# A change to a kernel

A Trainium2 kernel in Tile. Each change is traced through the code before it is run; then its result is given, and at the end why.

## The inputs

From the reference program:

~~~python
D_MODEL = 1024
BATCH = 1
SEQ = 1024
DEPTH = 1
CHUNK = 64
NORM_EPS = 1e-6
BRANCH_WIDTH = D_MODEL // 2
N_BRANCH = 3
GLA_HEADS = 4
GLA_DK = BRANCH_WIDTH // GLA_HEADS
GLA_DV = BRANCH_WIDTH // GLA_HEADS
GLA_RANK = 16
GLA_GATE_NORM = 16.0
S5_GROUP_CH = 16
S5_GROUPS = BRANCH_WIDTH // S5_GROUP_CH
S5_STATE = 64
S5_WIDTH = S5_GROUPS * S5_GROUP_CH
ML_HEADS = 4
ML_DH = BRANCH_WIDTH // ML_HEADS
ML_CONV = 4
D_FF = 2816
FFN_CONV = 3
GLA_QK = GLA_HEADS * GLA_DK
GLA_V = GLA_HEADS * GLA_DV
ML_W = ML_HEADS * ML_DH
IN_SPLITS = (GLA_QK, GLA_QK, GLA_V, GLA_RANK, GLA_V, S5_WIDTH,
             ML_W, ML_W, ML_W, ML_HEADS, ML_HEADS, ML_W, N_BRANCH * D_MODEL)
D_IN = sum(IN_SPLITS)
SPLIT_POINTS = tuple(int(v) for v in np.cumsum(IN_SPLITS)[:-1])
kernel_name = "hybrid_gla_s5_mlstm_convffn"
~~~

The reference program's inputs, by name, type and shape:

~~~text
x: float32 [1, 1024, 1024]
norm_mix_pre: float32 [1, 1024]
norm_mix_post: float32 [1, 1024]
norm_ffn_pre: float32 [1, 1024]
norm_ffn_post: float32 [1, 1024]
w_in: float32 [1, 1024, 7704]
gla_w_gk: float32 [1, 16, 512]
gla_b_gk: float32 [1, 512]
gla_norm: float32 [1, 128]
gla_w_proj: float32 [1, 512, 1024]
s5_a_re: float32 [1, 32, 64]
s5_a_im: float32 [1, 32, 64]
s5_log_dt: float32 [1, 32]
s5_b_re: float32 [1, 32, 64, 16]
s5_b_im: float32 [1, 32, 64, 16]
s5_c_re: float32 [1, 32, 16, 64]
s5_c_im: float32 [1, 32, 16, 64]
s5_d: float32 [1, 32, 16]
s5_w_glu: float32 [1, 512, 512]
s5_b_glu: float32 [1, 512]
s5_w_proj: float32 [1, 512, 1024]
ml_conv_w: float32 [1, 4, 1024]
ml_conv_b: float32 [1, 1024]
ml_b_i: float32 [1, 4]
ml_b_f: float32 [1, 4]
ml_w_proj: float32 [1, 512, 1024]
w_out: float32 [1, 1024, 1024]
ffn_w_up: float32 [1, 1024, 2816]
ffn_w_gate: float32 [1, 1024, 2816]
ffn_conv_w: float32 [1, 3, 2816]
ffn_conv_b: float32 [1, 2816]
ffn_w_down: float32 [1, 2816, 1024]
~~~

## The kernel

This version passes the check below. Parts that the changes do not touch are left out, as marked.

~~~python
import math
from contextlib import ExitStack
import concourse.bass as bass
import concourse.tile as tile
from concourse import mybir
from concourse._compat import with_exitstack
from concourse.masks import make_identity
F32 = mybir.dt.float32
F32R = mybir.dt.float32r
I32 = mybir.dt.int32
AF = mybir.ActivationFunctionType
ALU = mybir.AluOpType
AX = mybir.AxisListType
PSUM = bass.MemoryType.PSUM
DRAM = bass.MemoryType.DRAM
S = 1024
D = 1024
W = 512
RAW = 1
H = 4
DH = 128
DFF = 2816
NF = DFF // 128
EPS = 1e-6
C_Q, C_K, C_V, C_LR, C_R, C_SU = 0, 512, 1024, 1536, 1552, 2064
C_MQ, C_MK, C_MV, C_MI, C_MF, C_MO, C_G = 2576, 3088, 3600, 4112, 4116, 4120, 4632
@with_exitstack
def hybrid_layer(ctx: ExitStack, tc: tile.TileContext, a, out, dbg=None):
    nc = tc.nc
    pe, dve, act, pool, sync = nc.tensor, nc.vector, nc.scalar, nc.gpsimd, nc.sync
    const = ctx.enter_context(tc.tile_pool(name="const", bufs=1))
    wpool = ctx.enter_context(tc.tile_pool(name="w", bufs=2))
    small = ctx.enter_context(tc.tile_pool(name="small", bufs=4))
    ps2 = ctx.enter_context(tc.tile_pool(name="ps2", bufs=2, space=PSUM))
    ps1 = ctx.enter_context(tc.tile_pool(name="ps1", bufs=1, space=PSUM))
    dram = ctx.enter_context(tc.tile_pool(name="dram", bufs=1, space=DRAM))
    def big():
        return ps2.tile([128, 2, 512], F32, tag="z", name="z")
    def bank(shape):
        return ps1.tile(shape, F32, tag="m", name="m", bufs=3)
    def bank2(shape):
        return ps1.tile(shape, F32, tag="q", name="q", bufs=1)
    ident = const.tile([128, 128], F32, name="ident")
    make_identity(nc, ident)
    neghalf = const.tile([128, 8], F32, name="neghalf")
    pool.memset(neghalf, -0.5)
    pow_ins = []
    def rstd_of(ssq, n, width):
        r = small.tile([128, n], F32, tag="rstd", name="rstd")
        pool.tensor_scalar(r, ssq, 1.0 / width, EPS, op0=ALU.mult, op1=ALU.add)
        pow_ins.append(pool.tensor_tensor(r, r, neghalf[:, 0:n], op=ALU.pow))
        return r
    def after(first, then):
        tc.add_manual_dep(first.ins, then.ins.name,
                          mybir.DependencyInfo(mybir.DependencyClass.NoSync, mybir.DependencyReason.DATA),
                          reason="order")
    def split(hi, lo, src):
        act.copy(hi, src)
        dve.tensor_tensor(lo, src, hi.bitcast(F32), op=ALU.subtract)
    def load_w(srcs, rows, cols, step=0):
        raw = wpool.tile([128, rows, cols], F32, tag="raw", name="raw", bufs=RAW)
        hi = wpool.tile([128, rows, cols], F32R, tag="hi", name="hi")
        lo = wpool.tile([128, rows, cols], F32R, tag="lo", name="lo")
        for dst, src in srcs(raw):
            sync.dma_start(dst, src)
        for k in range(0, rows, step or rows):
            ks = slice(k, k + (step or rows))
            split(hi[:, ks, :], lo[:, ks, :], raw[:, ks, :])
        return hi, lo
    def col_tiles(w, cols):
        n = len(cols)
        return load_w(
            lambda raw: [
                (raw[:, :, i * 128:(i + 1) * 128],
                 w[:, c:c + 128].rearrange("(k p) c -> p k c", p=128))
                for i, c in enumerate(cols)
            ],
            w.shape[0] // 128, n * 128)
    def wide_tile(w, c0, n):
        return load_w(lambda raw: [(raw, w[:, c0:c0 + n].rearrange("(k p) c -> p k c", p=128))],
                      w.shape[0] // 128, n)
    def chan_major(wt, i, xh, xl, split_n=False):
        hi, lo = wt
        nk = hi.shape[1]
        ps = big()
        c = slice(i * 128, (i + 1) * 128)
        for ns in (((0,), (1,)) if split_n else ((0, 1),)):
            for k in range(nk):
                for p, (l, r) in enumerate(((hi, xh), (hi, xl), (lo, xh))):
                    for n in ns:
                        pe.matmul(ps[:, n, :], l[:, k, c], r(k, n),
                                  start=(k == 0 and p == 0), stop=(k == nk - 1 and p == 2))
        return ps
    def flat(ps):
        return ps.rearrange("p a b -> p (a b)")
    v_dram = [dram.tile([8, 128, W], F32, name=f"v{b}") for b in range(2)]
    su_dram = dram.tile([8, 128, W], F32, name="su")
    y_dram = [dram.tile([128, S], F32, name=f"y{j}") for j in range(4)]
    mg_dram = [dram.tile([128, S], F32, name=f"mg{j}") for j in range(8)]
    o_dram = [[dram.tile([128, S], F32, name=f"o{b}_{j}") for j in range(H)] for b in range(3)]
    x1_dram = [dram.tile([128, D], F32, name=f"x1_{i}") for i in range(8)]
    phase1 = ExitStack()
    up = phase1.enter_context(tc.tile_pool(name="u", bufs=1))
    uh = up.tile([128, 8, S], F32R, name="uh")
    ul = up.tile([128, 8, S], F32R, name="ul")
    evp = phase1.enter_context(tc.tile_pool(name="ev", bufs=2))
    s5p = phase1.enter_context(tc.tile_pool(name="s5", bufs=1))
    mc = phase1.enter_context(tc.tile_pool(name="mc", bufs=1))
    gp = phase1.enter_context(tc.tile_pool(name="g", bufs=14))
    def g(shape, dt=F32):
        return gp.tile(shape, dt, tag="g", name="g")
    def q4(shape):
        return s5p.tile(shape, F32, tag="q4", name="q4", bufs=9)
    def u_hi(k, n):
        return uh[:, k, n * 512:(n + 1) * 512]
    def u_lo(k, n):
        return ul[:, k, n * 512:(n + 1) * 512]
    w_in = a["w_in"][0]
    def transpose_split(src, hi_of, lo_of):
        for hf in range(2):
            ps = bank([128, 4, 128])
            for k in range(4):
                pe.transpose(ps[:, k, :], src[:, (hf * 4 + k) * 128:(hf * 4 + k + 1) * 128], ident)
            act.copy(hi_of(hf), ps)
            dve.tensor_tensor(lo_of(hf), ps, hi_of(hf).bitcast(F32), op=ALU.subtract)
    def tok_mm(wt, i, lhs, put, c0):
        hi, lo = wt
        ps = big()[:, 0, 0:hi.shape[2]]
        for k in range(8):
            for p, (l, r) in enumerate(((uh, hi), (ul, hi), (uh, lo))):
                pe.matmul(ps, lhs(l, k, i), r[:, k, :],
                          start=(k == 0 and p == 0), stop=(k == 7 and p == 2))
        put(i, c0, ps)
    def tok_lhs(l, k, i):
        return l[:, k, i * 128:(i + 1) * 128]
    def su_lhs(l, k, j):
        return l[:, k, j::8]
    def put_dram(dst):
        def put(i, c0, ps):
            n = min(ps.shape[1], W - c0)
            t = evp.tile([128, n], F32, tag="ev", name="ev")
            act.copy(t, ps[:, 0:n])
            sync.dma_start(dst[i, :, c0:c0 + n], t)
            if n < ps.shape[1]:
                act.copy(lif[:, i, :], ps[:, n:])
        return put
    lif = mc.tile([128, 8, 24], F32, name="lif")
    VN = 268
    def load_x(i):
        xt = g([128, D])
        for hf in range(2):
            c = slice(hf * 512, (hf + 1) * 512)
            sync.dma_start(xt[:, c], a["x"][0, i * 128:(i + 1) * 128, c])
        return xt
    ones = mc.tile([128, 128], F32, name="ones")
    pool.memset(ones, 1.0)
    grow = g([1, D])
    sync.dma_start(grow, a["norm_mix_pre"][0:1, :])
    xts = [load_x(0)]
    vw = [load_w(lambda raw: [(raw[:, k:k + 2, :],
                               w_in[k * 128:(k + 2) * 128, C_V:C_V + VN].rearrange("(k p) c -> p k c", p=128))
                              for k in range(0, 8, 2)], 8, VN, 2)]
    xts += [load_x(i) for i in range(1, 3)]
    gain = g([128, D])
    for hf in range(2):
        ps = bank([128, 512])
        pe.matmul(ps, ones[0:1, :], grow[:, hf * 512:(hf + 1) * 512], start=True, stop=True)
        act.copy(gain[:, hf * 512:(hf + 1) * 512], ps)
    for i in range(10):
        if i < 8:
            xt = xts[i]
            xn = g([128, D])
            ssq = small.tile([128, 1], F32, tag="ssq", name="ssq")
            act.activation(xn, xt, AF.Square, accum_out=ssq)
            r = rstd_of(ssq, 1, D)
            dve.scalar_tensor_tensor(out=xn, in0=xt, scalar=r[:, 0:1], in1=gain,
                                     op0=ALU.mult, op1=ALU.mult)
            t = slice(i * 128, (i + 1) * 128)
            transpose_split(xn, lambda hf: uh[:, hf * 4:hf * 4 + 4, t],
                            lambda hf: ul[:, hf * 4:hf * 4 + 4, t])
            if i + 3 < 8:
                xts.append(load_x(i + 3))
            if i == 0:
                vw.append(load_w(lambda raw: [
                    (raw[:, :, 0:260], w_in[:, C_V + VN:C_V + VN + 260].rearrange("(k p) c -> p k c", p=128)),
                    (raw[:, :, 260:268], w_in[:, C_MI:C_MI + 8].rearrange("(k p) c -> p k c", p=128))], 8, VN, 2))
            tok_mm(vw[0], i, tok_lhs, put_dram(v_dram[0]), 0)
        if i >= 2:
            tok_mm(vw[1], i - 2, tok_lhs, put_dram(v_dram[0]), VN)
    triu = mc.tile([128, 128], F32, name="triu")
    pool.affine_select(triu, ones, pattern=[[1, 128]], compare_op=ALU.is_ge, fill=0.0,
                       base=0, channel_multiplier=-1)
    sgn = mc.tile([128, 1], F32, name="sgn")
    pool.memset(sgn[0:64], 1.0)
    pool.memset(sgn[64:128], -1.0)
    sgnpi = mc.tile([128, 1], F32, name="sgnpi")
    twopi = 2.0 * math.pi * (1.0 - 2.0 ** -22)
    pool.memset(sgnpi[0:64], twopi)
    pool.memset(sgnpi[64:128], -twopi)
    rows = g([64, 128])
    pool.memset(rows, 0.0)
    sync.dma_start(rows[0:32], a["ml_conv_w"][0].rearrange("t (j p) -> (t j) p", p=128))
    sync.dma_start(rows[32:40], a["ml_conv_b"][0].rearrange("(j p) -> j p", p=128))
    sync.dma_start(rows[40:44], a["gla_b_gk"][0].rearrange("(j p) -> j p", p=128))
    sync.dma_start(rows[44:48], a["s5_b_glu"][0].rearrange("(j p) -> j p", p=128))
    sync.dma_start(rows[48:49], a["gla_norm"])
    ps = bank([128, 64])
    pe.transpose(ps, rows, ident[0:64, 0:64])
    cols = mc.tile([128, 64], F32, name="cols")
    dve.tensor_copy(cols, ps)
    ngk = mc.tile([128, 4], F32, name="ngk")
    dve.tensor_scalar(ngk, ps[:, 40:44], -1.0, None, op0=ALU.mult)
    half = mc.tile([128, 64], F32, name="half")
    dve.tensor_scalar(half, ps, 0.5, None, op0=ALU.mult)
    frow = g([88, 128])
    sync.dma_start(frow[0:66], a["ffn_conv_w"][0].rearrange("t (j p) -> (t j) p", p=128))
    sync.dma_start(frow[66:88], a["ffn_conv_b"][0].rearrange("(j p) -> j p", p=128))
    ps = bank([128, 88])
    pe.transpose(ps, frow, ident[0:88, 0:88])
    fcol = const.tile([128, 88], F32, name="fcol")
    dve.tensor_copy(fcol, ps)
    cmask = mc.tile([128, S], mybir.dt.bfloat16, name="cmask")
    pool.memset(cmask, 1.0)
    pool.memset(cmask.rearrange("p (c l) -> p c l", l=64)[:, :, 0:1], 0.0)
    pmask = g([128, 128])
    pool.tensor_copy(pmask, triu)
    pool.memset(pmask[0:64, 64:128], 0.0)
    imask = mc.tile([128, 1, 128], I32, name="imask")
    dve.tensor_copy(imask[:, 0, :], pmask)
    scz_t = g([128, 2, 4, 128])
    pool.memset(scz_t, 0.0)
    lrx = g([128, S], F32R)
    pool.memset(lrx.bitcast(F32), 0.0)
    for e in range(2):
        ps = bank([16, 4, 128])
        for q in range(4):
            pe.transpose(ps[:, q, :], lif[:, e * 4 + q, 0:16], ident)
        t = slice(e * 512, (e + 1) * 512)
        z = ps.rearrange("p a b -> p (a b)")
        act.copy(lrx[0:16, t], z)
        act.copy(lrx[64:80, t], z)
        dve.tensor_tensor(lrx[32:48, t], z, lrx[0:16, t].bitcast(F32), op=ALU.subtract)
    wgr = g([128, W])
    pool.memset(wgr, 0.0)
    for o in (0, 32, 64):
        sync.dma_start(wgr[o:o + 16, :], a["gla_w_gk"][0])
    wg = mc.tile([128, W], F32R, name="wg")
    wgl = g([128, W], F32R)
    split(wg, wgl, wgr)
    dve.tensor_copy(wg[64:96, :], wgl[64:96, :].bitcast(F32))
    def gla_gates(h):
        ps = big()
        for n in range(2):
            pe.matmul(ps[:, n, :], wg[:, h * 128:(h + 1) * 128], lrx[:, n * 512:(n + 1) * 512],
                      start=True, stop=True)
        z = flat(ps)
        bias = cols[:, 40 + h:41 + h]
        ax, mn, b = g([128, S]), g([128, S]), g([128, S])
        dve.tensor_scalar(mn, z, bias, 0.0, op0=ALU.add, op1=ALU.min)
        dve.scalar_tensor_tensor(out=ax, in0=mn, scalar=2.0, in1=z, op0=ALU.mult, op1=ALU.subtract)
        act.activation(ax, ax, AF.Exp, bias=ngk[:, h:h + 1])
        act.activation(ax, ax, AF.Ln, bias=1.0)
        dve.tensor_tensor(mn, mn, ax, op=ALU.subtract)
        dve.tensor_tensor_scan(b, cmask, mn, 0.0, op0=ALU.mult, op1=ALU.add)
        b3 = b.rearrange("p (c l) -> p c l", l=64)
        dve.tensor_tensor(mn.rearrange("p (c l) -> p c l", l=64),
                          b3[:, :, 63:64].to_broadcast([128, 16, 64]), b3, op=ALU.subtract)
        act.activation(ax, b, AF.Exp, scale=1.0 / 16)
        dec = small.tile([128, 16], F32, tag="dec", name="dec")
        act.copy(dec, ax[:, 63::64])
        act.activation(b, b, AF.Exp, scale=-1.0 / 16)
        act.activation(mn, mn, AF.Exp, scale=1.0 / 16)
        return ax, b, mn, dec
    def silu2(ps):
        t = g([128, S])
        act.activation(t, flat(ps), AF.Tanh, scale=0.5)
        dve.scalar_tensor_tensor(out=t, in0=t, scalar=1.0, in1=flat(ps), op0=ALU.add, op1=ALU.mult)
        return t
    def gla_inner(h, E, r2):
# ... lines 280 to 282 left out
        kt = g([128, 8, 128])
        for hf in range(2):
            ps = bank([128, 4, 128])
            for q in range(4):
                pr = hf * 4 + q
                pe.transpose(ps[:, q, :], kd[:, pr * 128:(pr + 1) * 128], ident)
            act.copy(kt[:, hf * 4:hf * 4 + 4, :], ps)
        for hf in range(2):
            ps = bank([128, 4, 128])
            for q in range(4):
                t = slice((hf * 4 + q) * 128, (hf * 4 + q + 1) * 128)
                pe.matmul(ps[:, q, :], ki[:, t], qd[:, t], start=True, stop=True)
            dve.copy_predicated(scz_t[:, hf], imask.to_broadcast([128, 4, 128]), ps)
        yield
        st = [g([128, 8, 128]) for _ in range(2)]
        pool.memset(st[0][:, 0, :], 0.0)
        for c in range(15):
# ... lines 300 to 302 left out
            pe.matmul(kv[:, c % 4, :], kt[p0:p0 + 64, pr, :], vt[p0:p0 + 64, pr, :],
                      start=True, stop=True)
            dve.scalar_tensor_tensor(
                out=st[(c + 1) // 8][:, (c + 1) % 8, :], in0=st[c // 8][:, c % 8, :],
                scalar=dec[:, c:c + 1], in1=kv[:, c % 4, :], op0=ALU.mult, op1=ALU.add)
        os_ = [g([128, 2, 4, 128]) for _ in range(2)]
        for hf in range(2):
            pa = bank([128, 4, 128])
            for q in range(4):
                pe.matmul(pa[:, q, :], scz_t[:, hf, q, :], vt[:, hf * 4 + q, :], start=True, stop=True)
            act.copy(os_[hf][:, 0], pa)
        yield
        yield
        for hf in range(2):
            oo, sq = os_[hf][:, 0], os_[hf][:, 1]
            pb = bank([128, 4, 128])
            for q in range(4):
                for e in range(2):
                    c = (hf * 4 + q) * 2 + e
                    pe.matmul(pb[e * 64:(e + 1) * 64, q, :], qd[:, c * 64:(c + 1) * 64],
                              st[c // 8][:, c % 8, :], start=True, stop=True)
            dve.tensor_tensor(oo, oo, pb, op=ALU.add)
            pool.tensor_tensor(sq, oo, oo, op=ALU.mult)
            ssq = small.tile([128, 4], F32, tag="ssq4", name="ssq4")
            dve.tensor_reduce(ssq, sq, axis=AX.X, op=ALU.add)
            rs = rstd_of(ssq, 4, DH)
            dve.tensor_tensor(oo, oo, rs.unsqueeze(2).to_broadcast([128, 4, 128]), op=ALU.mult)
        yield
        for hf in range(2):
            po = bank([128, 4, 128])
            for q in range(4):
                pe.transpose(po[:, q, :], os_[hf][:, 0, q, :], ident)
            t = slice(hf * 512, (hf + 1) * 512)
            dve.scalar_tensor_tensor(out=r2[0][:, t], in0=po.rearrange("p a b -> p (a b)"),
                                     scalar=half[:, 48:49], in1=r2[0][:, t], op0=ALU.mult, op1=ALU.mult)
        sync.dma_start(o_dram[0][h], r2[0])
    bi = mc.tile([128, 4], F32, name="bi")
    sync.dma_start(bi, a["ml_b_i"][0:1, :].broadcast_to([128, 4]))
    bf = mc.tile([128, 4], F32, name="bf")
    sync.dma_start(bf, a["ml_b_f"][0:1, :].broadcast_to([128, 4]))
    def mt(name, shape=(128, 4, 8)):
        return mc.tile(list(shape), F32, name=name)
    def f32c(t):
        return t.rearrange("p h j -> p (h j)")
    c_dram = dram.tile([32, 128], F32, name="c_dram")
    aa, s_in, enm, kwx, scx = mt("aa"), mt("s_in"), mt("enm"), mt("kwx"), mt("scx")
    kscale = 0.25 * DH ** -0.5
    def ml_gates():
        pack = g([128, 1032])
        free = [0]
        def mt(name, shape=(128, 4, 8)):
            n = math.prod(shape[1:])
            t = pack[0:shape[0], free[0]:free[0] + n]
            free[0] += n
            if len(shape) == 2:
                return t
            d = "abc"[:len(shape) - 1]
            return t.rearrange(f"p ({' '.join(d)}) -> p {' '.join(d)}", **{c: m for c, m in zip(d, shape[1:])})
        ig, xf, lf, e1 = mt("ig"), mt("xf"), mt("lf"), mt("e1")
        for dst, b_, o in ((ig, bi, 16), (xf, bf, 20)):
            dve.tensor_tensor(dst.rearrange("p h j -> p j h"), lif[:, :, o:o + 4],
                              b_.unsqueeze(1).to_broadcast([128, 8, 4]), op=ALU.add)
        dve.scalar_tensor_tensor(out=e1, in0=xf, scalar=-1.0, in1=xf, op0=ALU.mult, op1=ALU.max)
        act.activation(e1, e1, AF.Exp, scale=-1.0)
        act.activation(e1, e1, AF.Ln, bias=1.0)
        dve.tensor_scalar(lf, xf, 0.0, None, op0=ALU.min)
        dve.tensor_tensor(lf, lf, e1, op=ALU.subtract)
        yield
        ps = bank([128, 32])
        pe.matmul(ps, triu, f32c(lf), start=True, stop=True)
        bb = mt("bb")
        dve.tensor_copy(f32c(bb), ps)
        dve.tensor_tensor(aa, ig, bb, op=ALU.subtract)
        ps = bank([1, 32])
        pe.matmul(ps, ones[:, 0:1], f32c(lf), start=True, stop=True)
        blr = mt("blr", (1, 4, 8))
        dve.tensor_copy(f32c(blr), ps)
        yield
        ps = bank([32, 128])
        pe.transpose(ps, f32c(aa), ident)
        rowt = mt("rowt", (32, 3, 128))
        at, cm, ct = rowt[:, 0, :], rowt[:, 1, :], rowt[:, 2, :]
# ... lines 385 to 387 left out
        ps = bank([1, 32])
        pe.matmul(ps, cm[:, 127:128], ident[0:32, 0:32], start=True, stop=True)
        cmr = mt("cmr", (1, 4, 8))
        dve.tensor_copy(f32c(cmr), ps)
        d0 = mt("d0", (1, 4, 8))
        pool.memset(d0[:, :, 0:1], -3.0e38)
        dve.tensor_copy(d0[:, :, 1:8], blr[:, :, 0:7])
        dve.tensor_scalar(cmr[:, :, 0:1], cmr[:, :, 0:1], 0.0, None, op0=ALU.max)
        mcr = mt("mcr", (1, 2, 4, 8))
        dve.tensor_tensor_scan(f32c(mcr[:, 1]), f32c(d0), f32c(cmr), 0.0, op0=ALU.add, op1=ALU.max)
# ... lines 398 to 400 left out
        ps = bank([32, 1])
        pe.matmul(ps, f32c(mcr[:, 0]), ones[0:1, 0:1], start=True, stop=True)
        mcol = mt("mcol", (32, 1))
        dve.tensor_copy(mcol, ps)
        dve.tensor_scalar(ct, cm, mcol[:, 0:1], None, op0=ALU.max)
        sync.dma_start(c_dram, ct)
        ps = bank([128, 2, 32])
        pe.matmul(ps, ones[0:1, :], mcr.rearrange("p a h j -> p (a h j)"), start=True, stop=True)
        mb = mt("mb", (128, 2, 32))
        dve.tensor_copy(mb, ps)
        yield
        ps = bank([128, 32])
        pe.transpose(ps, ct, ident[0:32, 0:32])
        ctk = mt("ctk")
        dve.tensor_copy(f32c(ctk), ps)
        dve.tensor_tensor(f32c(s_in), mb[:, 0, :], f32c(ctk), op=ALU.subtract)
        act.activation(s_in, s_in, AF.Exp)
        dve.tensor_tensor(enm, bb, ctk, op=ALU.add)
        act.activation(enm, enm, AF.Exp, scale=-1.0)
        dve.tensor_tensor(f32c(kwx), f32c(aa), mb[:, 1, :], op=ALU.subtract)
        act.activation(kwx, kwx, AF.Exp)
        dve.tensor_scalar(kwx, kwx, kscale, None, op0=ALU.mult)
        dve.tensor_tensor(f32c(scx), mb[:, 0, :], mb[:, 1, :], op=ALU.subtract)
        act.activation(scx, scx, AF.Exp)
    def conv_silu2(ps, j):
        z = flat(ps)
        acc, t = g([128, S]), g([128, S])
        act.activation(acc, z, AF.Identity, scale=cols[:, 24 + j:25 + j], bias=cols[:, 32 + j:33 + j])
        for k in range(1, 4):
            dve.scalar_tensor_tensor(out=acc[:, k:], in0=z[:, 0:S - k],
                                     scalar=cols[:, (3 - k) * 8 + j:(3 - k) * 8 + j + 1],
                                     in1=acc[:, k:], op0=ALU.mult, op1=ALU.add)
        act.activation(t, acc, AF.Tanh, scale=0.5)
        dve.scalar_tensor_tensor(out=t, in0=t, scalar=1.0, in1=acc, op0=ALU.add, op1=ALU.mult)
        return t
    def ml_weights(h):
        wm = g([128, 8, 128])
        sync.dma_start(wm, c_dram[h * 8:(h + 1) * 8, :].unsqueeze(0).broadcast_to([128, 8, 128]))
        for j in range(8):
            act.activation(wm[:, j, :], wm[:, j, :], AF.Exp, scale=-1.0, bias=aa[:, h, j:j + 1])
        pool.affine_select(wm, wm, pattern=[[0, 8], [1, 128]], compare_op=ALU.is_ge, fill=0.0,
                           base=0, channel_multiplier=-1)
        return wm
    def ml_inner(h, wm, qm, km, tm):
# ... lines 445 to 455 left out
        for e in range(2):
            ps = bank([128, 4, 128])
            for q in range(4):
                t = slice((e * 4 + q) * 128, (e * 4 + q + 1) * 128)
                pe.matmul(ps[:, q, :], km[:, t], qm[:, t], start=True, stop=True)
            dve.scalar_tensor_tensor(out=wm[:, e * 4:e * 4 + 4, :], in0=ps, scalar=kscale,
                                     in1=wm[:, e * 4:e * 4 + 4, :], op0=ALU.mult, op1=ALU.mult)
# ... lines 463 to 465 left out
        for j in range(7):
            if j % 3 == 0:
                kv = bank([128, 3, 129])
            pe.matmul(kv[:, j % 3, :], kw[:, j, :], vx[:, j, :], start=True, stop=True)
            dve.scalar_tensor_tensor(out=st[:, j + 1, :], in0=st[:, j, :], scalar=scx[:, h, j:j + 1],
                                     in1=kv[:, j % 3, :], op0=ALU.mult, op1=ALU.add)
        yield
        nn = g([128, 8, 129])
        for j0, n in ((0, 3), (3, 3), (6, 2)):
            pa, pb = bank([128, 3, 129]), bank([128, 3, 129])
            for q in range(n):
                j = j0 + q
                pe.matmul(pb[:, q, :], qm[:, j * 128:(j + 1) * 128], st[:, j, :], start=True, stop=True)
                pe.matmul(pa[:, q, :], wm[:, j, :], vx[:, j, :], start=True, stop=True)
            dst = nn[:, j0:j0 + n, :]
            dve.tensor_tensor(dst, pb[:, 0:n, :],
                              s_in[:, h, j0:j0 + n].unsqueeze(2).to_broadcast([128, n, 129]), op=ALU.mult)
            dve.tensor_tensor(dst, dst, pa[:, 0:n, :], op=ALU.add)
        rd = small.tile([128, 8], F32, tag="rd", name="rd")
        dve.scalar_tensor_tensor(out=rd, in0=nn[:, :, 128], scalar=-1.0, in1=nn[:, :, 128],
                                 op0=ALU.mult, op1=ALU.max)
        dve.tensor_tensor(rd, rd, enm[:, h, :], op=ALU.max)
        dve.tensor_scalar(rd, rd, 2.0, None, op0=ALU.mult)
        dve.reciprocal(rd, rd)
        hd = g([128, 8, 128])
        dve.tensor_tensor(hd, nn[:, :, 0:128], rd.unsqueeze(2).to_broadcast([128, 8, 128]), op=ALU.mult)
        yield
        for e in range(2):
            po = bank([128, 4, 128])
            for q in range(4):
                pe.transpose(po[:, q, :], hd[:, e * 4 + q, :], ident)
            t = slice(e * 512, (e + 1) * 512)
            dve.scalar_tensor_tensor(out=tm[0][:, t], in0=tm[0][:, t], scalar=1.0,
                                     in1=po.rearrange("p a b -> p (a b)"), op0=ALU.add, op1=ALU.mult)
        sync.dma_start(o_dram[2][h], tm[0])
    def mul(o, x, y):
        pool.tensor_tensor(o, x, y, op=ALU.mult)
    def add(o, x, y):
        pool.tensor_tensor(o, x, y, op=ALU.add)
    def sub(o, x, y):
        pool.tensor_tensor(o, x, y, op=ALU.subtract)
    ptab = s5p.tile([128, 18, 32], F32, name="ptab")
    gtab = s5p.tile([128, 16, 32], F32, name="gtab")
    pr_t, pi_t = ptab[:, 0:9, :], ptab[:, 9:18, :]
    g_r, g_i = gtab[:, 0:8, :], gtab[:, 8:16, :]
    r8, t_hi, t_lo = (s5p.tile([128, 32], F32, name=n) for n in ("r8", "t_hi", "t_lo"))
    drow = s5p.tile([16, 32], F32, name="drow")
    iob = s5p.tile([128, 1, 128], F32, name="iob")
    magic = 1.5 * 2.0 ** 23
    def s5_base():
# ... lines 516 to 523 left out
        io = pool.iota(iob, pattern=[[0, 1], [1, 128]], base=0, channel_multiplier=0,
                  allow_small_or_imprecise_dtypes=True)
        after(last_a, io)
        ps = bank2([128, 2, 32])
        for i in range(2):
# ... lines 529 to 531 left out
        act.activation(ldt, ldt, AF.Exp)
        after(last_a, pool.tensor_tensor(mg, ldt, a_re, op=ALU.mult))
        act.activation(r8, mg, AF.Exp, scale=8.0)
        act.activation(mg, mg, AF.Exp)
# ... lines 536 to 539 left out
        dve.tensor_scalar(kk, th, 1.0 / (2.0 * math.pi), magic, op0=ALU.mult, op1=ALU.add)
        dve.tensor_scalar(kk, kk, -magic, None, op0=ALU.add)
        for c in (c1, c2, c3):
            dve.scalar_tensor_tensor(out=th, in0=kk, scalar=-c, in1=th, op0=ALU.mult, op1=ALU.add)
        dve.tensor_scalar(t1, th, 4.0 / math.pi, None, op0=ALU.mult)
        dve.tensor_scalar(kk, t1, magic, None, op0=ALU.add)
        dve.tensor_scalar(kk, kk, -magic, None, op0=ALU.add)
        sub(t1, t1, kk)
        fine = 1.5 * 2.0 ** 7
        dve.tensor_scalar(t_hi, t1, fine, None, op0=ALU.add)
        dve.tensor_scalar(t_hi, t_hi, -fine, None, op0=ALU.add)
        sub(t_lo, t1, t_hi)
        dve.tensor_scalar(th, th, 3.1415925, -3.1415925, op0=ALU.min, op1=ALU.max)
# ... lines 553 to 559 left out
        mul(pi_t[:, 1, :], mg, sn)
        dve.tensor_scalar(zr, pr_t[:, 1, :], -1.0, None, op0=ALU.add)
        mul(den, a_re, a_re)
        mul(t1, a_im, a_im)
# ... lines 564 to 574 left out
        def cmul(o_r, o_i, x_r, x_i, y_r, y_i, n):
            mul(o_r, x_r, y_r)
            mul(tp[:, 0:n, :], x_i, y_i)
            sub(o_r, o_r, tp[:, 0:n, :])
            mul(o_i, x_r, y_i)
            mul(tp[:, 0:n, :], x_i, y_r)
            add(o_i, o_i, tp[:, 0:n, :])
# ... lines 582 to 592 left out
    def s5_set(s):
        gs = slice(s * 4, s * 4 + 4)
        full = [128, 4, 8, 16]
        sq_ = [128, 4, 128]
        c0 = (s % 2) * 64
        def over_j(t):
            return t.unsqueeze(2).to_broadcast(full)
        def over_h(t):
            return t.rearrange("p n g -> p g n").unsqueeze(3).to_broadcast(full)
        bst = s5p.tile([128, 2, 4, 16], F32, tag="bst", name="bst", bufs=1)
        for i, nm, p0 in ((0, "s5_b_re", 0), (0, "s5_b_im", 64), (1, "s5_b_im", 0), (1, "s5_b_re", 64)):
            sync.dma_start(bst[p0:p0 + 64, i], a[nm][0, gs].rearrange("g p h -> p g h"))
        cl = s5p.tile([64, 3, 64], F32, tag="cl", name="cl", bufs=1)
# ... lines 606 to 615 left out
        ps = bank2([128, 2, 64])
        for i in range(2):
            pe.transpose(ps[:, i, :], cl[:, i:i + 2, :].rearrange("p a b -> p (a b)"), ident[0:64, 0:64])
        c01 = s5p.tile([128, 2, 4, 16], F32, tag="c01", name="c01", bufs=1)
        dve.tensor_scalar(c01[:, 0].rearrange("p g h -> p (g h)"), ps[:, 0, :], sgn[:, 0:1], None, op0=ALU.mult)
        dve.tensor_scalar(c01[:, 1].rearrange("p g h -> p (g h)"), ps[:, 1, :], -1.0, None, op0=ALU.mult)
        ca, tmp = q4(full), q4(full)
        pool.tensor_tensor(ca, over_j(c01[:, 0]), over_h(pr_t[:, 1:9, gs]), op=ALU.mult)
# ... lines 624 to 627 left out
        ps = bank2(sq_)
        for q in range(4):
            pe.transpose(ps[:, q, :], ba[:, q].rearrange("p j h -> p (j h)"), ident)
        act.copy(bv, ps)
        ps = bank2(sq_)
        for q in range(4):
            pe.transpose(ps[:, q, :], zr_[:, q].rearrange("p j h -> p (j h)"), ident)
        act.copy(ut, ps)
        kt = s5p.tile([16, 4, 15, 16], F32, tag="kt", name="kt", bufs=1)
        pool.memset(kt[:, :, 0:7, :], 0.0)
        ps = bank2([16, 4, 128])
        for q in range(4):
            pe.matmul(ps[:, q, 0:16], ba[:, q, 0, :], c01[:, 0, q, :], start=True, stop=True)
            pe.matmul(ps[:, q, 16:128], ba[:, q, 0, :],
                      ca[:, q, 0:7, :].rearrange("p n h -> p (n h)"), start=True, stop=True)
        act.copy(kt[:, :, 7:15, :], ps.rearrange("p q (n h) -> p q n h", h=16))
        dd = s5p.tile([16, 4, 16], F32, tag="dd", name="dd", bufs=1)
        pool.tensor_tensor(dd, ident[0:16, 0:16].unsqueeze(1).to_broadcast([16, 4, 16]),
# ... lines 646 to 653 left out
        for i in range(2):
            dve.tensor_scalar(pk, ph, magic, None, op0=ALU.add)
            dve.tensor_scalar(pk, pk, -magic, None, op0=ALU.add)
            sub(ph, ph, pk)
            if i == 0:
# ... lines 659 to 666 left out
        ps = bank2(sq_)
        for q in range(4):
            pe.matmul(ps[:, q, :], bv[:, q, :], ut[:, q, :], start=True, stop=True)
        act.copy(vv, ps)
        act.copy(ww[0:64], ps[64:128])
        act.copy(ww[64:128], ps[0:64])
        w1, w2, t1, xx = q4(sq_), q4(sq_), q4(sq_), q4([128, 4, 129])
        pool.memset(xx[:, :, 0:1], 0.0)
        def vtt(o, x, y, op):
            dve.tensor_tensor(o, x, y, op=op)
# ... lines 677 to 680 left out
        vtt(t1, vv, sn, ALU.mult)
        vtt(w2, w2, t1, ALU.subtract)
        for w, o in ((w1, vv), (w2, ww)):
            for q in range(4):
# ... lines 685 to 687 left out
        vtt(w1, vv, cs, ALU.mult)
        vtt(xx[:, :, 1:129], w1, t1, ALU.subtract)
        yield
        yield
        if s % 2 == 0:
            ysp.append(s5p.tile([128, 8, 128], F32, tag="ys", name="ys", bufs=1))
        ys = ysp[-1]
        dst = ys[:, :, c0:c0 + 64].rearrange("p j (g h) -> p g j h", h=16)
        ps = bank2(sq_)
        for q in range(4):
            pe.matmul(ps[:, q, :], ut[:, q, :], tt[:, q, :], start=True, stop=True)
        act.copy(dst, ps.rearrange("p q (j h) -> p q j h", h=16))
        ps = bank2(sq_)
        for q in range(4):
            pe.matmul(ps[:, q, :], xx[:, q, 0:128], ca[:, q].rearrange("p n h -> p (n h)"),
                      start=True, stop=True)
        dve.tensor_tensor(dst, dst, ps.rearrange("p q (j h) -> p q j h", h=16), op=ALU.add)
        if s % 2 == 0:
# ... lines 706 to 715 left out
    def s5_all():
        s5_base()
        yield
        for s in range(8):
            while s // 4 not in su_done:
                yield
            yield from s5_set(s)
            yield
    def glu():
        yh, yl = [], []
        for j in range(4):
            t, th_, tl = g([128, S]), g([128, S], F32R), g([128, S], F32R)
            sync.dma_start(t, y_dram[j])
            split(th_, tl, t)
            yh.append(th_)
            yl.append(tl)
        glu_w = wide_tile(a["s5_w_glu"][0], 0, 512)
        for j in range(4):
            ps = chan_major(glu_w, j, lambda k, n: yh[k][:, n * 512:(n + 1) * 512],
                            lambda k, n: yl[k][:, n * 512:(n + 1) * 512])
            t, y, o = g([128, S]), g([128, S]), g([128, S])
            sync.dma_start(y, y_dram[j])
# ... lines 738 to 743 left out
    def advance():
        for gen in list(running):
            try:
                next(gen)
            except StopIteration:
                running.remove(gen)
    def pump(n):
        for _ in range(n):
            advance()
    def su_half(hf, mid=None):
        wt = wide_tile(w_in, C_SU + hf * 256, 256)
        for i in range(8):
            tok_mm(wt, i, su_lhs, put_dram(su_dram), hf * 256)
            if i % 4 == 3:
                advance()
            if i == 1 and mid:
                mid()
        su_done.append(hf)
    su_done = []
    gates0 = []
    su_half(0, lambda: gates0.append(gla_gates(0)))
    E = gates0[0]
    running.append(ml_gates())
    running.append(s5_all())
    for h in range(H):
        wt = col_tiles(w_in, [C_K + h * 128, C_Q + h * 128])
        pk = flat(chan_major(wt, 0, u_hi, u_lo))
        advance()
# ... lines 772 to 775 left out
        dve.scalar_tensor_tensor(out=E[0], in0=pq, scalar=DH ** -0.5, in1=E[0], op0=ALU.mult, op1=ALU.mult)
        r2 = [None]
        running.append(gla_inner(h, E, r2))
        if h % 2 == 0:
            rw = col_tiles(w_in, [C_R + h * 128, C_R + (h + 1) * 128])
        E = gla_gates(h + 1) if h + 1 < H else None
        ps = chan_major(rw, h % 2, u_hi, u_lo)
        advance()
        r2[0] = silu2(ps)
    for hf in range(2):
        wt = wide_tile(w_in, C_MV + hf * 256, 256)
        for i in range(8):
            tok_mm(wt, i, tok_lhs, put_dram(v_dram[1]), hf * 256)
            if i % 4 == 3:
                advance()
    for h in range(H):
        wt = col_tiles(w_in, [C_MK + h * 128, C_MQ + h * 128])
        wm = ml_weights(h)
        ps = chan_major(wt, 0, u_hi, u_lo)
        advance()
        km = conv_silu2(ps, 4 + h)
        ps = chan_major(wt, 1, u_hi, u_lo)
        advance()
        qm = conv_silu2(ps, h)
        if h % 2 == 0:
            ow = col_tiles(w_in, [C_MO + h * 128, C_MO + (h + 1) * 128])
        ps = chan_major(ow, h % 2, u_hi, u_lo)
        advance()
        tm = g([128, S])
        act.activation(tm, flat(ps), AF.Tanh, scale=0.5)
        last = ml_inner(h, wm, qm, km, [tm])
        running.append(last)
    su_half(1)
    m_dram = dram.tile([8, 128, 7, 128], F32, name="m_dram")
    m7_dram = dram.tile([8, 128, 128], F32, name="m7_dram")
    pend = []
    def flush():
        while pend:
            pend.pop(0)()
    for bi_, b in enumerate((0, 2, 1)):
# ... lines 816 to 820 left out
        w_proj = a[("gla_w_proj", "s5_w_proj", "ml_w_proj")[b]][0]
        sc = 0.5 if b == 1 else 1.0
        oh, ol = [], []
        def load_o(b=b, sc=sc, oh=oh, ol=ol):
            for j in range(H):
                t, th_, tl = g([128, S]), g([128, S], F32R), g([128, S], F32R)
                sync.dma_start(t, o_dram[b][j])
                act.mul(th_, t, sc)
                dve.scalar_tensor_tensor(out=tl, in0=t, scalar=sc, in1=th_.bitcast(F32),
                                         op0=ALU.mult, op1=ALU.subtract)
                oh.append(th_)
                ol.append(tl)
        for jj in range(4):
            gw = wide_tile(w_in, C_G + b * D + jj * 256, 256)
            for e in range(2):
                j = jj * 2 + e
# ... lines 837 to 847 left out
                if e == 0:
                    pr = wpool.tile([128, 4, 256], F32, tag="raw", name="raw", bufs=RAW)
                    sync.dma_start(pr, w_proj[:, jj * 256:(jj + 1) * 256].rearrange("(k p) c -> p k c", p=128))
                    pw_ = (g([128, 4, 256], F32R), g([128, 4, 256], F32R))
                    split(pw_[0], pw_[1], pr)
                def ymm(j=j, e=e, t=t, pw_=pw_, oh=oh, ol=ol, bi_=bi_):
                    ps = chan_major(pw_, e, lambda k, n: oh[k][:, n * 512:(n + 1) * 512],
                                    lambda k, n: ol[k][:, n * 512:(n + 1) * 512])
                    advance()
                    dve.scalar_tensor_tensor(out=t, in0=t, scalar=1.0, in1=flat(ps), op0=ALU.add, op1=ALU.mult)
# ... lines 858 to 861 left out
                    if bi_ < 2:
                        sync.dma_start(mg_dram[j], t)
                    else:
                        md = m_dram[:, :, j, :] if j < 7 else m7_dram
                        sync.dma_start(md.rearrange("i p t -> p i t"),
                                       t.rearrange("p (i t) -> p i t", t=128))
                pend.append(ymm)
    flush()
    phase1.close()
    u2p = ctx.enter_context(tc.tile_pool(name="u2", bufs=1, reuse_waits="tile"))
    vh = u2p.tile([128, 8, S], F32R, name="vh")
    vl = u2p.tile([128, 8, S], F32R, name="vl")
    with tc.tile_pool(name="dt", bufs=2, reuse_waits="tile") as dt, tc.tile_pool(name="wo", bufs=1, reuse_waits="tile") as wop:
        gpost = wop.tile([128, D], F32, name="gpost")
        sync.dma_start(gpost, a["norm_mix_post"][0:1, :].broadcast_to([128, D]))
        gpre = wop.tile([128, D], F32, name="gpre")
        sync.dma_start(gpre, a["norm_ffn_pre"][0:1, :].broadcast_to([128, D]))
        wo = {}
        for nh in range(2):
            for kh in range(2):
                raw = wpool.tile([128, 4, 512], F32, tag="raw", name="raw", bufs=RAW)
                sync.dma_start(raw, a["w_out"][0, kh * 512:(kh + 1) * 512, nh * 512:(nh + 1) * 512]
                               .rearrange("(k p) c -> p k c", p=128))
                if nh == 0:
                    hi = wpool.tile([128, 4, 512], F32R, tag="hi", name="hi")
                    lo = wpool.tile([128, 4, 512], F32R, tag="lo", name="lo")
                else:
                    hi = wop.tile([128, 4, 512], F32R, name=f"woh{kh}")
                    lo = wop.tile([128, 4, 512], F32R, name=f"wol{kh}")
                for k in range(4):
                    split(hi[:, k, :], lo[:, k, :], raw[:, k, :])
                wo[nh, kh] = (hi, lo)
        for i in range(8):
            ts = slice(i * 128, (i + 1) * 128)
            mr = dt.tile([128, 8, 128], F32, tag="mr", name="mr")
            sync.dma_start(mr[:, 0:7, :], m_dram[i])
            sync.dma_start(mr[:, 7, :], m7_dram[i])
            mh = dt.tile([128, 8, 128], F32R, tag="mh", name="mh")
            ml = dt.tile([128, 8, 128], F32R, tag="ml", name="ml")
            for ks in (slice(0, 7), slice(7, 8)):
                act.mul(mh[:, ks, :], mr[:, ks, :], 0.5)
                dve.scalar_tensor_tensor(out=ml[:, ks, :], in0=mr[:, ks, :], scalar=0.5,
                                         in1=mh[:, ks, :].bitcast(F32), op0=ALU.mult, op1=ALU.subtract)
            ps = big()
            for nh in range(2):
                for k in range(8):
                    hi, lo = wo[nh, k // 4]
                    for p, (l, r) in enumerate(((mh, hi), (ml, hi), (mh, lo))):
                        pe.matmul(ps[:, nh, :], l[:, k, :], r[:, k % 4, :],
                                  start=(k == 0 and p == 0), stop=(k == 7 and p == 2))
            x1 = dt.tile([128, D], F32, tag="x1", name="x1")
            xr = dt.tile([128, D], F32, tag="xr", name="xr")
            sync.dma_start(xr, a["x"][0, ts, :])
            ssq = small.tile([128, 1], F32, tag="ssq", name="ssq")
            act.activation(x1, flat(ps), AF.Square, accum_out=ssq)
            r = rstd_of(ssq, 1, D)
            dve.scalar_tensor_tensor(out=x1, in0=flat(ps), scalar=r[:, 0:1], in1=gpost, op0=ALU.mult, op1=ALU.mult)
            dve.tensor_tensor(x1, x1, xr, op=ALU.add)
            sync.dma_start(x1_dram[i], x1)
            flush()
            def post(x1=x1, xr=xr, ts=ts):
                ssq = small.tile([128, 1], F32, tag="ssq", name="ssq")
                act.activation(xr, x1, AF.Square, accum_out=ssq)
                r = rstd_of(ssq, 1, D)
                dve.scalar_tensor_tensor(out=xr, in0=x1, scalar=r[:, 0:1], in1=gpre, op0=ALU.mult, op1=ALU.mult)
                transpose_split(xr, lambda hf: vh[:, hf * 4:hf * 4 + 4, ts],
                                lambda hf: vl[:, hf * 4:hf * 4 + 4, ts])
            pend.append(post)
        flush()
    def v_hi(k, n):
        return vh[:, k, n * 512:(n + 1) * 512]
    def v_lo(k, n):
        return vl[:, k, n * 512:(n + 1) * 512]
    acp = ctx.enter_context(tc.tile_pool(name="acc", bufs=1, reuse_waits="tile"))
    hp = ctx.enter_context(tc.tile_pool(name="h", bufs=4, reuse_waits="tile"))
    tp2 = ctx.enter_context(tc.tile_pool(name="ft", bufs=2, reuse_waits="tile"))
    acc = [acp.tile([128, D], F32, name=f"acc{i}") for i in range(8)]
    gfin = acp.tile([128, D], F32, name="gfin")
    sync.dma_start(gfin, a["norm_ffn_post"][0:1, :].broadcast_to([128, D]))
    w_up, w_gt, w_dn = a["ffn_w_up"][0], a["ffn_w_gate"][0], a["ffn_w_down"][0]
    def up_gate(f):
        fc = slice(f * 128, (f + 1) * 128)
        wt = load_w(lambda raw: [(raw[:, :, 0:128], w_up[:, fc].rearrange("(k p) c -> p k c", p=128)),
                                 (raw[:, :, 128:256], w_gt[:, fc].rearrange("(k p) c -> p k c", p=128))], 8, 256)
        z = flat(chan_major(wt, 0, v_hi, v_lo, split_n=(f == 0)))
        cv = tp2.tile([128, S], F32, tag="cv", name="cv")
# ... lines 948 to 954 left out
        hh = hp.tile([128, S], F32R, tag="hh", name="hh")
        hl = hp.tile([128, S], F32R, tag="hl", name="hl")
# ... lines 957 to 979 left out
    def finish(i):
        ssq = small.tile([128, 1], F32, tag="ssq", name="ssq")
        t = tp2.tile([128, D], F32, tag="cv", name="cv")
        act.activation(t, acc[i], AF.Square, accum_out=ssq)
        r = rstd_of(ssq, 1, D)
        x1 = tp2.tile([128, D], F32, tag="x1", name="x1")
        sync.dma_start(x1, x1_dram[i])
        for hf in range(2):
# ... lines 988 to 997 left out
_INS = ['x', 'norm_mix_pre', 'norm_mix_post', 'norm_ffn_pre', 'norm_ffn_post', 'w_in',
# ... lines 999 to 1003 left out
_OUTS = [((1, 1024, 1024), 'float32')]
def kernel(**inputs):
# ... lines 1006 to 1012 left out
    for name in _INS:
        a = _np.ascontiguousarray(inputs[name])
        arrays[f"in_{name}_dram"] = a
        args[name] = nc.dram_tensor(f"in_{name}_dram", a.shape, _mybir.dt.from_np(a.dtype), kind="ExternalInput").ap()
    outs = []
    for i, (shape, dtype) in enumerate(_OUTS):
        dt = _mybir.dt.from_np(_np.dtype(dtype))
        outs.append(nc.dram_tensor(f"out_{i}_dram", shape, dt, kind="ExternalOutput").ap())
# ... lines 1021 to 1025 left out
~~~

## The check

Each version is built for the chip and then run in the instruction-level simulator with its race detector on. The run must end, and the outputs must be finite and agree with the reference within bounds. A version can fail by a data race, a semaphore race, a deadlock, NaN or inf, wrong values, a read of memory that it has not written, or a refusal by the build. The simulator fills memory that was never written with NaN and refuses most reads of bytes that still belong to an earlier tile. Tile gives a tile its slot at its first write; tiles of one tag take their slots in the order in which the code first writes them, while other ready work may be reordered; a deadlock over slots is found when the kernel is built. The race detector takes semaphore waits and drains, with what follows from them, as order. Queue order serves between TensorE's matmuls and transposes, except in the row-tile case below; on another engine it does not order a compute instruction's write after an earlier compute instruction's read, whatever the distance. It also counts as data races, when nothing orders them, two engines on one PSUM bank and 32-partition quadrant, reads included; two matmuls from different row tiles of one tiling mode into one bank and quadrant; and two Pool instructions in which different Q7 cores both read or both write the same 16 partitions, the cores being counted from each operand's start partition. A wait on an engine's compute instruction covers its earlier compute instructions. Most reads of SBUF or PSUM bytes last written under another tensor's name are refused, padding included.

## Change 1, to the kernel above

~~~diff
--- before.py
+++ after.py
@@ -51,21 +51,30 @@
         pow_ins.append(pool.tensor_tensor(r, r, neghalf[:, 0:n], op=ALU.pow))
         return r
     def after(first, then):
-        tc.add_manual_dep(first.ins, then.ins.name,
+        tc.add_manual_dep(then.ins, first.ins.name,
                           mybir.DependencyInfo(mybir.DependencyClass.NoSync, mybir.DependencyReason.DATA),
                           reason="order")
+    chain = [False]
+    tail = {}
+    def ordered(eng, ins):
+        if chain[0]:
+            if eng in tail:
+                after(tail[eng], ins)
+            tail[eng] = ins
+        return ins
     def split(hi, lo, src):
-        act.copy(hi, src)
-        dve.tensor_tensor(lo, src, hi.bitcast(F32), op=ALU.subtract)
-    def load_w(srcs, rows, cols, step=0):
+        ordered("act", act.copy(hi, src))
+        ordered("dve", dve.tensor_tensor(lo, src, hi.bitcast(F32), op=ALU.subtract))
+    def load_w(srcs, rows, cols, late=None):
         raw = wpool.tile([128, rows, cols], F32, tag="raw", name="raw", bufs=RAW)
         hi = wpool.tile([128, rows, cols], F32R, tag="hi", name="hi")
         lo = wpool.tile([128, rows, cols], F32R, tag="lo", name="lo")
         for dst, src in srcs(raw):
             sync.dma_start(dst, src)
-        for k in range(0, rows, step or rows):
-            ks = slice(k, k + (step or rows))
-            split(hi[:, ks, :], lo[:, ks, :], raw[:, ks, :])
+        if late is None:
+            split(hi, lo, raw)
+        else:
+            late.append((hi, lo, raw))
         return hi, lo
     def col_tiles(w, cols):
         n = len(cols)
@@ -121,8 +130,7 @@
             ps = bank([128, 4, 128])
             for k in range(4):
                 pe.transpose(ps[:, k, :], src[:, (hf * 4 + k) * 128:(hf * 4 + k + 1) * 128], ident)
-            act.copy(hi_of(hf), ps)
-            dve.tensor_tensor(lo_of(hf), ps, hi_of(hf).bitcast(F32), op=ALU.subtract)
+            split(hi_of(hf), lo_of(hf), ps)
     def tok_mm(wt, i, lhs, put, c0):
         hi, lo = wt
         ps = big()[:, 0, 0:hi.shape[2]]
@@ -139,10 +147,10 @@
         def put(i, c0, ps):
             n = min(ps.shape[1], W - c0)
             t = evp.tile([128, n], F32, tag="ev", name="ev")
-            act.copy(t, ps[:, 0:n])
+            ordered("act", act.copy(t, ps[:, 0:n]))
             sync.dma_start(dst[i, :, c0:c0 + n], t)
             if n < ps.shape[1]:
-                act.copy(lif[:, i, :], ps[:, n:])
+                ordered("act", act.copy(lif[:, i, :], ps[:, n:]))
         return put
     lif = mc.tile([128, 8, 24], F32, name="lif")
     VN = 268
@@ -157,36 +165,53 @@
     grow = g([1, D])
     sync.dma_start(grow, a["norm_mix_pre"][0:1, :])
     xts = [load_x(0)]
+    late = []
     vw = [load_w(lambda raw: [(raw[:, k:k + 2, :],
                                w_in[k * 128:(k + 2) * 128, C_V:C_V + VN].rearrange("(k p) c -> p k c", p=128))
-                              for k in range(0, 8, 2)], 8, VN, 2)]
-    xts += [load_x(i) for i in range(1, 3)]
+                              for k in range(0, 8, 2)], 8, VN, late)]
+    xts += [load_x(i) for i in range(1, 4)]
     gain = g([128, D])
     for hf in range(2):
         ps = bank([128, 512])
         pe.matmul(ps, ones[0:1, :], grow[:, hf * 512:(hf + 1) * 512], start=True, stop=True)
         act.copy(gain[:, hf * 512:(hf + 1) * 512], ps)
+    xns = []
+    def norm(i):
+        if 0 < i < 5:
+            xts.append(load_x(i + 3))
+        xn = g([128, D])
+        ssq = small.tile([128, 1], F32, tag="ssq", name="ssq")
+        ordered("act", act.activation(xn, xts[i], AF.Square, accum_out=ssq))
+        r = rstd_of(ssq, 1, D)
+        ordered("dve", dve.scalar_tensor_tensor(out=xn, in0=xts[i], scalar=r[:, 0:1], in1=gain,
+                                                op0=ALU.mult, op1=ALU.mult))
+        xns.append(xn)
+    def chunks(w, ks):
+        hi, lo, raw = w
+        for k in ks:
+            split(hi[:, k:k + 2, :], lo[:, k:k + 2, :], raw[:, k:k + 2, :])
+    chain[0] = True
+    norm(0)
+    chunks(late[0], (0,))
     for i in range(10):
         if i < 8:
-            xt = xts[i]
-            xn = g([128, D])
-            ssq = small.tile([128, 1], F32, tag="ssq", name="ssq")
-            act.activation(xn, xt, AF.Square, accum_out=ssq)
-            r = rstd_of(ssq, 1, D)
-            dve.scalar_tensor_tensor(out=xn, in0=xt, scalar=r[:, 0:1], in1=gain,
-                                     op0=ALU.mult, op1=ALU.mult)
             t = slice(i * 128, (i + 1) * 128)
-            transpose_split(xn, lambda hf: uh[:, hf * 4:hf * 4 + 4, t],
+            if i > 0 and i + 1 < 8:
+                norm(i + 1)
+            transpose_split(xns[i], lambda hf: uh[:, hf * 4:hf * 4 + 4, t],
                             lambda hf: ul[:, hf * 4:hf * 4 + 4, t])
-            if i + 3 < 8:
-                xts.append(load_x(i + 3))
             if i == 0:
+                chunks(late[0], (2, 4, 6))
                 vw.append(load_w(lambda raw: [
                     (raw[:, :, 0:260], w_in[:, C_V + VN:C_V + VN + 260].rearrange("(k p) c -> p k c", p=128)),
-                    (raw[:, :, 260:268], w_in[:, C_MI:C_MI + 8].rearrange("(k p) c -> p k c", p=128))], 8, VN, 2))
+                    (raw[:, :, 260:268], w_in[:, C_MI:C_MI + 8].rearrange("(k p) c -> p k c", p=128))], 8, VN, late))
+                norm(1)
+            if i in (1, 2):
+                chunks(late[1], (i * 4 - 4, i * 4 - 2))
             tok_mm(vw[0], i, tok_lhs, put_dram(v_dram[0]), 0)
         if i >= 2:
             tok_mm(vw[1], i - 2, tok_lhs, put_dram(v_dram[0]), VN)
+    chain[0] = False
     triu = mc.tile([128, 128], F32, name="triu")
     pool.affine_select(triu, ones, pattern=[[1, 128]], compare_op=ALU.is_ge, fill=0.0,
                        base=0, channel_multiplier=-1)
~~~

### Trace

1. Hunks in the diff's order.
 - `after`: the two arguments of `add_manual_dep` change places. `ordered` is new: when `chain[0]` is set, it links each instruction to the last one of the same engine key.
 - `split`: both instructions pass through `ordered`. `load_w`: `step` goes and `late` comes; with `late` the split is deferred. Tags raw (1 slot), hi and lo (2 each).
 - `transpose_split`: its copy and subtract become one `split` (PSUM tag m, 3 slots).
 - `put_dram`: the `ev` and `lif` copies go through `ordered`.
 - Prologue: four x tiles are loaded first, `norm` and `chunks` appear, and the norm of tile i+1 moves ahead of the transposes of tile i. Tags g (14), ssq and rstd (4 each).

2. Which way does the edge of `after` point now? The call is `tc.add_manual_dep(then.ins, first.ins.name, ...)`, in the API's terms from `then` to `first`. The sibling call `issue_after(ins)`, which queues instructions behind `ins`, adds an edge "to `ins` from each instruction the block traces". So an edge runs from the later instruction to the one it follows, and the new order makes `then` follow `first`. The opposite reading would make chained instructions wait on later ones. In the act chain, Square of tile 0 would then have to follow the copies out of its own transposes, which is a cycle. The wording of `issue_after` speaks against that reading; it remains the main uncertainty.

3. What does the swap do to the old callers? In `s5_base`, `after(last_a, io)` and the `mg` product now follow `last_a`. The definition of `last_a` is left out. The printed uses pass Pool instructions as `then`, and `s5_base` is first advanced in the h = 0 iteration, after the eight prologue `rstd_of` calls. No printed line shows a cycle there.

4. Can a chain close a cycle with data? Every chain edge leads from an instruction to an earlier-traced one of the same engine. Data edges also lead back in trace order. A cycle therefore needs a slot whose new tile is written before the old tile's last traced access. Each tag is checked next.

5. raw, one slot. Tile 0 is read by `chunks(late[0], (0,))` before the loop and by `(2, 4, 6)` at i=0. Only after those does the second `load_w` issue its DMAs. Tile 1 is read at i=1 with `(0, 2)` and at i=2 with `(4, 6)`, since `i * 4 - 4` gives 0 then 4. The next raw user is `su_half(0)`, after the loop. No reader of an old raw tile is traced after the new write.

6. Are the weights complete before use? `tok_mm(vw[0], 0)` follows all four chunks, rows 0 to 7. `tok_mm(vw[1], 0)` occurs at i=2, after rows 4 to 7 are split there; rows 0 to 3 came at i=1. Raw columns are covered too: 0:260 and 260:268 by two DMAs, or row pairs 0, 2, 4, 6 for the first weight. hi and lo take both slots of their tags, and `su_half(0)` reuses them after the last `tok_mm` calls, at i=7 and i=9.

7. x tiles and indices. Initially `xts` holds 0 to 3. `norm(1)` to `norm(4)` append tiles 4 to 7. `norm(0)` precedes the loop, `norm(1)` is at i=0, and i=1 to 6 call `norm(2)` to `norm(7)`. At i=7 the test `i + 1 < 8` stops it. So `xns[i]` exists before each `transpose_split(xns[i], ...)`, the last being `xns[7]`.

8. g, 14 slots. First-write order: grow, x0, x1, x2, x3, gain, xn0, x4, xn1, x5, xn2, x6, xn3, x7, which is 14. xn4 takes a used slot. By i=3 grow was last read by the gain matmul, x0 by `norm(0)`, and xn0 by the transposes of i=0; all are traced earlier. xn5 to xn7 have equally finished predecessors. Each x tile is at most three norms ahead, and each xn one iteration ahead. No held slot waits on later code.

9. Other slots. Two ssq and rstd tiles can be in use around one iteration, against four slots. Each bank of tag m in `transpose_split` is written by four transposes and read by one `split`, before a reuse three tiles later. Each z tile is read by `put` immediately; for vw[1] the `lif` copy is the last read, before the next `big()` rotation can need it. Each ev tile is written by act and read by its DMA before the second next copy. In act order at i=2: Square of tile 3, two transpose copies, two chunk copies, the `ev` copies, then `lif`. Every input of those comes from PE, DMA or earlier act work, so the chain can advance.

10. DVE chain at i=2: the normalising product of tile 3, two transpose subtracts, two chunk subtracts. The product waits for Square 3, x3 and the Pool pow, none of which needs a later DVE instruction. The chain's first product reads `gain`, whose act copies are unchained and earlier in trace, fed by PE alone.

11. Is a needed wait lost behind a NoSync edge? Consecutive chained act instructions write distinct tiles or slices; the `ev` and `lif` copies only share reads of one PSUM tile. Consecutive DVE writes likewise go to distinct xn, ul or lo regions. So no consecutive pair carries a direct read-after-write or overwrite that the manual edge could replace, and ordinary semaphores still cover the cross-engine dependencies.

12. Operands and banks. `split(hi_of(hf), lo_of(hf), ps)` emits what stood there: act reads PSUM, then VectorE takes one PSUM input `ps` and one SBUF input `hi`. The Trainium skill allows VectorE at most one tensor input from PSUM, which holds. Act and VectorE share the bank, but the subtract reads `hi`, which the act copy produces, so its wait on that write also orders the two bank reads. In `post` the chain is off, and the pair has the same shapes [128, 4, 128].

13. Interface and space. The printed remaining `load_w` callers pass three arguments, so `late=None` splits at once. `chain[0] = False` stops the links before `su_half`. No tile gains size or slots; the g maximum stays the [128, 8, 129] tile.

14. Forecast: no fault follows from the printed code. The riskiest new access is the read of `vw[1]` at i=2, closed by `chunks(late[1], (i * 4 - 4, i * 4 - 2))` just before it. The remaining doubt is the edge direction, where the opposite meaning would deadlock at build; the wording of `issue_after` favours the new order. A pass is expected.

Verdict before the run: it passes the check (chance of passing: 87 in 100).

### Result

The version passed the check.

## Why change 1 passed

A near version deadlocked:

~~~text
DeadlockException: Deadlock detected!
Tile kt_2122 (needed by I-2123, InstMemset from kernel.py::662) is waiting for a slot of tag 'kt' (without tag= or offset=, a tile's tag is its name) of pool 's5' (bufs=1); all of that tag's slots are held by kt_1474.
Tile raw_191 (needed by I-194, InstDMACopy from kernel.py::73) is waiting for a slot of tag 'raw' (without tag= or offset=, a tile's tag is its name) of pool 'w' (bufs=1); all of that tag's slots are held by raw_139.
Tile dd_2134 (needed by I-2135, InstTensorTensor from kernel.py::670) is waiting for a slot of tag 'dd' (without tag= or offset=, a tile's tag is its name) of pool 's5' (bufs=1); all of that tag's slots are held by dd_1486.
[cut]
~~~

From that version to this one:

~~~diff
--- before.py
+++ after.py
@@ -52,5 +52,5 @@
         return r
     def after(first, then):
-        tc.add_manual_dep(first.ins, then.ins.name,
+        tc.add_manual_dep(then.ins, first.ins.name,
                           mybir.DependencyInfo(mybir.DependencyClass.NoSync, mybir.DependencyReason.DATA),
                           reason="order")
~~~

The riskiest point is the direction of the manual edges. `ordered` calls `after(tail[eng], ins)` for each chained act and dve instruction after the first of its engine. In the passing version, `tc.add_manual_dep(then.ins, first.ins.name, ...)` makes the later instruction follow the earlier one, so manual and data edges both lead back in trace order.

The near version differs only in having `first.ins, then.ins.name`. Its DeadlockException fits this effect: each chained instruction had to follow its successor. The copies from `late[0]` then wait for those from `late[1]`, which need the second raw load. That load needs the single raw slot, still held until the first copies finish. This likely is the pair `raw_191` and `raw_139`; the message names the tiles, not the weights. Square of tile 0 would also wait on copies of its own transposes. The `kt` and `dd` lines are likely consequences.

With the printed order, all chunks of `late[0]` precede the second `load_w`, and `chunks(late[1], (i * 4 - 4, i * 4 - 2))` precedes `tok_mm(vw[1], i - 2, ...)`.

The rule that slots must be freed before reuse comes from the message. The two runs differ in the argument order alone, so they show that it decides; which instruction each order makes wait is read from the deadlock. The old argument order passed earlier, where the printed code calls `after` only in `s5_base` and no chain existed; `last_a` is left out.

On a chip. No chip run of this version is shown, and a pass in the simulator leaves that open.

The trace in hindsight. Step 2 decided it: the edge runs from the later instruction to the one it follows, and the old order would cycle. That reading rested on analogy with `issue_after`, a guess that the near version's deadlock now supports. Step 2 named Square of tile 0, while the message reports raw slots; both cycles follow from the reversed chain. Step 3 rested partly on the left-out definition of `last_a`; the pass settles that no cycle arises there. Steps 5 and 8 recount correctly: one raw slot, and 14 first writes of tag g before xn4. Step 1 is too general: at i=0 `norm(1)` is traced after the transposes of tile 0, and only from i=1 on does the norm of tile i+1 come ahead of the transposes of tile i.

To carry over. When manual ordering edges are chained over many instructions, check which argument of `add_manual_dep` is made to wait, then check that every edge leads back in trace order, especially across tags with one slot such as raw.
